# A change to a kernel

A Trainium2 kernel in Tile. Each change is traced through the code before it is run; then its result is given, and at the end why.

## The inputs

From the reference program:

~~~python
D_MODEL = 1024
BATCH = 1
SEQ = 512
DEPTH = 1
HEAD_DIM = 64
SWA_HEADS = 8
SWA_KV_HEADS = 2
SWA_WINDOW = 128
SB_HEADS = 8
BLOCK = 128
SWA_Q = SWA_HEADS * HEAD_DIM
SWA_KV = SWA_KV_HEADS * HEAD_DIM
SB_W = SB_HEADS * HEAD_DIM
MIX_WIDTH = SWA_Q + SB_W
IN_COLS = SWA_Q + 2 * SWA_KV + 3 * SB_W
PEER_HEADS = 8
PEER_KEY_DIM = 256
PEER_N_KEYS = 128
PEER_N_EXPERTS = PEER_N_KEYS * PEER_N_KEYS
PEER_TOPK = 16
PEER_BLOCK = 128
DEEPNORM_ALPHA = (2.0 * DEPTH) ** 0.25
DEEPNORM_BETA = (8.0 * DEPTH) ** -0.25
LN_EPS = 1e-5
kernel_name = "hybrid_swa_stickbreak_peer_deepnorm_adaln"
_first_inputs = setup_inputs
_narrow_inputs = setup_inputs
~~~

The reference program's inputs, by name, type and shape:

~~~text
x: float32 [1, 512, 1024]
c: float32 [1, 1024]
w_ada: float32 [1, 1024, 6144]
b_ada: float32 [1, 6144]
w_in: float32 [1, 1024, 2304]
swa_sinks: float32 [1, 8]
group_norm_a: float32 [1, 512]
group_norm_b: float32 [1, 512]
w_out: float32 [1, 1024, 1024]
ln1_g: float32 [1, 1024]
ln1_b: float32 [1, 1024]
peer_w_q: float32 [1, 1024, 2048]
peer_sub_keys: float32 [1, 8, 2, 128, 128]
peer_u: float32 [1, 16384, 1024]
peer_v: float32 [1, 16384, 1024]
ln2_g: float32 [1, 1024]
ln2_b: float32 [1, 1024]
~~~

## The kernel

This version passes the check below.

~~~python
import math
from contextlib import ExitStack
import concourse.bass as bass
import concourse.tile as tile
from concourse import mybir
from concourse._compat import with_exitstack
F32 = mybir.dt.float32
F32R = mybir.dt.float32r
BF16 = mybir.dt.bfloat16
I32 = mybir.dt.int32
U32 = mybir.dt.uint32
AF = mybir.ActivationFunctionType
OP = mybir.AluOpType
AX = mybir.AxisListType
PSUM = bass.MemoryType.PSUM
DRAM = bass.MemoryType.DRAM
P = 128
D = 1024
DC = 8
S = 512
TB = 4
HD = 64
NH = 8
NK = 128
TOPK = 16
NHP = 16
EPS = 1e-5
ALPHA = 2.0 ** 0.25
NEG = -1e30
LOWEST = -3.0e38
ND = 384
TG = 32
NTG = ND // TG
LOOK = 32
WR = 4
RING = 4
UNITS_A = 236
EARLY = 2
LATE = 5
LAST = 120
CW = 80
STAIR = [(0, 1, 16, 0), (1, 1, 8, 16), (2, 1, 5, 24), (3, 1, 4, 32),
         (4, 1, 3, 40), (5, 3, 2, 48), (8, 8, 1, 72)]
def _d(nc, name, ap, eng=None):
    pass
@with_exitstack
def tile_block(ctx, tc, xr, xT, ccol, wada, bcol, brow, wqk, wv, sinks, gncol, wout,
               ln1c, ln1r, wq, keys, u_rows, uT, v_rows, ln2r, out):
    nc = tc.nc
    V, A, G, T = nc.vector, nc.scalar, nc.gpsimd, nc.tensor
    const = ctx.enter_context(tc.tile_pool(name="const", bufs=1))
    keep = ctx.enter_context(tc.tile_pool(name="keep", bufs=1))
    dram = ctx.enter_context(tc.tile_pool(name="dram", bufs=1, space=DRAM))
    wsp = ctx.enter_context(tc.tile_pool(name="wsp", bufs=2))
    small = ctx.enter_context(tc.tile_pool(name="small", bufs=2))
    A.preload_act_table_set("natural_log_exp_and_others")
    x1_d = dram.tile([S, D], F32, name="x1_d")
    w_d = dram.tile([NTG, P, NK * TG], F32, name="w_d")
    ones = const.tile([P, P], F32, name="ones")
    V.memset(ones, 1.0)
    ident = const.tile([P, P], F32, name="ident")
    G.affine_select(out=ident, in_=ones, pattern=[[1, P]], compare_op=OP.is_equal, fill=0.0,
                    base=0, channel_multiplier=-1)
    iota = const.tile([P, NK], F32, name="iota")
    G.iota(iota, pattern=[[1, NK]], base=0, channel_multiplier=0, allow_small_or_imprecise_dtypes=True)
    iota16 = const.tile([P, P, TOPK], BF16, name="iota16")
    G.iota(iota16, pattern=[[0, P], [1, TOPK]], base=0, channel_multiplier=0, allow_small_or_imprecise_dtypes=True)
    gate2 = keep.tile([P, D], F32, name="gate2")
    def split(src, hi, lo, eng=None):
        A.activation(hi, src, AF.Copy)
        (eng or V).tensor_tensor(lo, src, hi.bitcast(F32), op=OP.subtract)
    def load_split(src, shape, tag, pool, eng=None, rawtag=None, rawbufs=None):
        raw = pool.tile(shape, F32, name=f"{tag}raw", tag=rawtag or f"{tag}raw", bufs=rawbufs)
        nc.sync.dma_start(raw, src)
        hi = pool.tile(shape, F32R, name=f"{tag}hi", tag=f"{tag}hi")
        lo = pool.tile(shape, F32R, name=f"{tag}lo", tag=f"{tag}lo")
        split(raw, hi, lo, eng)
        return hi, lo
    def rsqrt(y, var, tmp):
        v, t = tmp
        V.tensor_scalar(v, var, EPS, None, op0=OP.add)
        A.activation(y, v, AF.Ln)
        A.activation(y, y, AF.Exp, scale=-0.5)
        V.tensor_tensor(t, y, y, op=OP.mult)
        V.tensor_tensor(t, t, v, op=OP.mult)
        V.tensor_scalar(t, t, -0.5, 1.5, op0=OP.mult, op1=OP.add)
        V.tensor_tensor(y, y, t, op=OP.mult)
    def layer_norm_core(r, xn, pool, nm, eng=None):
        st = pool.tile([P, 2, 6], F32, name=f"{nm}st")
        for i in range(2):
            V.bn_stats(out=st[:, i, :], in_=r[:, i * 512:(i + 1) * 512])
        mv = pool.tile([P, 2], F32, name=f"{nm}mv")
        V.bn_aggr(out=mv, in_=st)
        rs = pool.tile([P, 1], F32, name=f"{nm}rs")
        tm = pool.tile([P, 2], F32, name=f"{nm}tm")
        rsqrt(rs, mv[:, 1:2], [tm[:, 0:1], tm[:, 1:2]])
        if eng is None:
            V.tensor_scalar(xn, r, mv[:, 0:1], rs, op0=OP.subtract, op1=OP.mult)
        else:
            nb = pool.tile([P, 1], F32, name=f"{nm}nb")
            V.scalar_tensor_tensor(nb, mv[:, 0:1], -1.0, rs, op0=OP.mult, op1=OP.mult)
            A.activation(xn, r, AF.Identity, scale=rs, bias=nb)
    with ExitStack() as front:
        fc = front.enter_context(tc.tile_pool(name="fc", bufs=1, side="right", reuse_waits="tile"))
        fa_cm = tc.tile_pool(name="fa", bufs=2, side="right")
        fa = fa_cm.__enter__()
        fw_cm = tc.tile_pool(name="fw", bufs=2)
        fw = fw_cm.__enter__()
        ps_cm = tc.tile_pool(name="psf", bufs=2, space=PSUM)
        ps = ps_cm.__enter__()
        cc = fc.tile([P, DC], F32, name="cc")
        nc.sync.dma_start(cc, ccol)
        bc = fc.tile([P, 48], F32, name="bc")
        nc.sync.dma_start(bc, bcol)
        silu = fc.tile([P, DC], F32, name="silu")
        A.activation(silu, cc, AF.Exp, scale=-1.0)
        V.tensor_scalar(silu, silu, 1.0, None, op0=OP.add)
        V.reciprocal(silu, silu)
        V.tensor_tensor(silu, silu, cc, op=OP.mult)
        adac = fc.tile([P, 48], F32, name="adac")
        def ada_acc(g):
            acc = fa.tile([P, D], F32, name="acc")
            for q in range(4):
                w = fa.tile([P, 2, D], F32, name="wa", tag="big", bufs=4)
                nc.sync.dma_start(w, wada[g, :, q * 2 * D:(q + 1) * 2 * D].rearrange("p (c n) -> p c n", c=2))
                for i in range(2):
                    dc = q * 2 + i
                    if dc == 0:
                        V.tensor_scalar(acc, w[:, i], silu[:, 0:1], None, op0=OP.mult)
                    else:
                        V.scalar_tensor_tensor(acc, w[:, i], silu[:, dc:dc + 1], acc, op0=OP.mult, op1=OP.add)
            return acc
        def ada_cols(g):
            acc = ada_acc(g)
            p = ps.tile([P, 512], F32, name="adap", tag="m", bufs=1)
            for dc in range(DC):
                T.matmul(p[:, dc:dc + 1], acc[:, dc * P:(dc + 1) * P], ones[:, 0:1], start=True, stop=True,
                         skip_group_check=True)
            V.tensor_tensor(adac[:, g * 8:g * 8 + 8], p[:, :DC], bc[:, g * 8:g * 8 + 8], op=OP.add)
        def ada_rows(g, dst, i):
            acc = ada_acc(g)
            bb = fa.tile([P, D], F32, name="bb", bufs=1)
            nc.sync.dma_start(bb, brow[i:i + 1, :].to_broadcast([P, D]))
            for h in range(2):
                p = ps.tile([P, 512], F32, name="adap", tag="m", bufs=1)
                T.matmul(p, ones, acc[:, h * 512:(h + 1) * 512], start=True, stop=True)
                V.tensor_tensor(dst[:, h * 512:(h + 1) * 512], p, bb[:, h * 512:(h + 1) * 512], op=OP.add)
        def load_w_in(i):
            return load_split(wqk[i].rearrange("p (c n) -> p c n", c=DC), [P, DC, P], "u", wsp)
        hhi = fc.tile([P, DC, S], F32R, name="hhi")
        hlo = fc.tile([P, DC, S], F32R, name="hlo")
        ada_cols(0)
        ada_cols(1)
        oT = fw.tile([P, DC, S], F32, name="oT", bufs=1)
        xts = []
        for dc in range(DC):
            xt = oT[:, dc]
            nc.sync.dma_start(xt, xT[:, dc * S:(dc + 1) * S])
            xts.append(xt)
        w0, w1 = load_w_in(0), load_w_in(1)
        sc1 = fc.tile([P, DC], F32, name="sc1")
        V.tensor_scalar(sc1, adac[:, 8:16], 1.0, None, op0=OP.add)
        for dc in range(DC):
            xt = xts[dc]
            if dc % 2:
                A.activation(xt, xt, AF.Identity, scale=sc1[:, dc:dc + 1], bias=adac[:, dc:dc + 1])
            else:
                V.tensor_scalar(xt, xt, sc1[:, dc:dc + 1], adac[:, dc:dc + 1], op0=OP.mult, op1=OP.add)
            split(xt, hhi[:, dc], hlo[:, dc])
        def proj_chunk(i, nm, w=None):
            hi, lo = w or load_w_in(i)
            p = ps.tile([P, S], F32, name="pj", tag="m", bufs=1)
            for dc in range(DC):
                for n, (a, b) in enumerate(((hi, hhi), (hi, hlo), (lo, hhi))):
                    T.matmul(p, a[:, dc], b[:, dc], start=(dc == 0 and n == 0), stop=(dc == DC - 1 and n == 2))
            o = fw.tile([P, S], F32, name=nm, tag=nm)
            A.activation(o, p, AF.Copy, scale=0.125 if nm[0] == "q" else 1.0)
            return o
        vr = fw.tile([P, TB, 640], F32, name="vr", bufs=1)
        def proj_v():
            for half in range(2):
                raw = fa.tile([P, DC, 320], F32, name="vwraw", tag="big", bufs=4)
                nc.sync.dma_start(raw, wv[:, half].rearrange("p (c n) -> p c n", c=DC))
                hi = fa.tile([P, DC, 320], F32R, name="vwhi", tag="big", bufs=4)
                lo = fa.tile([P, DC, 320], F32R, name="vwlo", tag="big", bufs=4)
                split(raw, hi, lo)
                for tb in range(TB):
                    p = ps.tile([P, S], F32, name="pj", tag="m", bufs=1)
                    t = slice(tb * P, (tb + 1) * P)
                    for dc in range(DC):
                        for n, (a, b) in enumerate(((hhi, hi), (hhi, lo), (hlo, hi))):
                            T.matmul(p[:, :320], a[:, dc, t], b[:, dc], start=(dc == 0 and n == 0),
                                     stop=(dc == DC - 1 and n == 2))
                    A.activation(vr[:, tb, half * 320:(half + 1) * 320], p[:, :320], AF.Copy)
        negtri = fw.tile([P, P], F32, name="negtri", bufs=1)
        negone = fw.tile([P, P], F32, name="negone", bufs=1)
        V.memset(negone, -1.0)
        G.affine_select(out=negtri, in_=negone, pattern=[[-1, P]], compare_op=OP.is_ge, fill=0.0,
                        base=0, channel_multiplier=1)
        ZO = {0: 0, 1: 512, 3: 896, 2: 1024}
        ZW = 1280
        def causal(t):
            v3 = t.rearrange("p (a b) -> p a b", b=512)[:, :, :P] if t.shape[1] % 512 == 0 else None
            assert v3 is not None
            G.affine_select(out=v3, in_=v3, pattern=[[0, 3], [1, P]], compare_op=OP.is_gt, fill=0.0,
                            base=0, channel_multiplier=-1)
            G.affine_select(out=t[:, 896:1024], in_=t[:, 896:1024], pattern=[[1, P]], compare_op=OP.is_gt, fill=0.0,
                            base=0, channel_multiplier=-1)
        gn = fc.tile([P, DC], F32, name="gn")
        nc.sync.dma_start(gn, gncol)
        def finish_o(o, c):
            A.activation(oT[:, c], o, AF.Copy, scale=gn[:, c:c + 1])
            g = c // 4
            if c % 4 == 0:
                A.activation(sqa[:, g], o, AF.Square)
                return
            sq = fw.tile([P, S], F32, name="sq", bufs=1)
            A.activation(sq, o, AF.Square)
            G.tensor_tensor(sqa[:, g], sqa[:, g], sq, op=OP.add)
        sqa = fw.tile([P, 2, S], F32, name="sqa", bufs=1)
        def sb_pair(j, qt, kt):
            o = ps.tile([P, S], F32, name="oacc", tag="o")
            for r in range(2):
                rs = slice(r * HD, (r + 1) * HD)
                z = ps.tile([P, 1536], F32, name="z", tag="z", bufs=1)
                for kb in range(TB):
                    n = S - kb * P
                    T.matmul(z[:, ZO[kb]:ZO[kb] + n], kt[rs, kb * P:(kb + 1) * P], qt[rs, kb * P:],
                             start=(kb != 3), stop=False, skip_group_check=True)
                e = fw.tile([P, 1536], F32, name="e", bufs=3)
                A.activation(e[:, :ZW], z[:, :ZW], AF.Abs)
                A.activation(e[:, :ZW], e[:, :ZW], AF.Exp, scale=-1.0)
                A.activation(e[:, :ZW], e[:, :ZW], AF.Ln, bias=1.0)
                sp = e
                V.scalar_tensor_tensor(sp[:, :ZW], z[:, :ZW], 0.0, e[:, :ZW], op0=OP.max, op1=OP.add)
                causal(sp)
                su = fw.tile([P, 256], F32, name="su", bufs=1)
                V.tensor_tensor(su, sp[:, 640:896], sp[:, 1024:1280], op=OP.add)
                V.tensor_tensor(su[:, P:], su[:, P:], sp[:, 896:1024], op=OP.add)
                for kb in range(TB):
                    n = S - kb * P
                    T.matmul(z[:, ZO[kb]:ZO[kb] + n], negtri, sp[:, ZO[kb]:ZO[kb] + n], start=False,
                             stop=(kb == 3), skip_group_check=True)
                    if kb == 0:
                        T.matmul(z[:, 128:256], negone, sp[:, 512:640], start=False, stop=False, skip_group_check=True)
                        T.matmul(z[:, 256:512], negone, su, start=False, stop=False, skip_group_check=True)
                        continue
                    for k2 in range(kb + 1, TB):
                        n2 = S - k2 * P
                        T.matmul(z[:, ZO[kb] + n - n2:ZO[kb] + n], negone, sp[:, ZO[k2]:ZO[k2] + n2],
                                 start=False, stop=(k2 == 3), skip_group_check=True)
                a = e
                A.activation(a[:, :ZW], z[:, :ZW], AF.Exp)
                causal(a)
                h = 2 * j + r
                for kb in range(TB):
                    n = S - kb * P
                    T.matmul(o[rs, kb * P:], vr[:, kb, 128 + h * HD:128 + (h + 1) * HD], a[:, ZO[kb]:ZO[kb] + n],
                             start=(kb == 0), stop=(kb == 3), skip_group_check=True)
            finish_o(o, 4 + j)
        sink = fw.tile([P, NH], F32, name="sink", bufs=1)
        nc.sync.dma_start(sink, sinks.to_broadcast([P, NH]))
        dist = fw.tile([P, 2 * P], F32, name="dist", bufs=1)
        G.iota(dist, pattern=[[-1, 2 * P]], base=P, channel_multiplier=1, allow_small_or_imprecise_dtypes=True)
        def swa_pair(j, qt, kt):
            prs = fw.tile([P, TB, 2, 2 * P], F32, name="prs", bufs=1)
            nm = small.tile([P, TB, 2], F32, name="nm")
            den = small.tile([P, TB, 2], F32, name="den")
            bias = fw.tile([P, 2, 2 * P], F32, name="bias", bufs=1)
            for r in range(2):
                h = j + 4 * r
                V.tensor_scalar(bias[:, r], dist, -(2.0 ** (-(h + 1.0))), None, op0=OP.mult)
            for keep_op, base, cm, st in ((OP.is_ge, P, 1, -1), (OP.is_gt, 0, -1, 1)):
                G.affine_select(out=bias, in_=bias, pattern=[[0, 2], [st, 2 * P]], compare_op=keep_op, fill=NEG,
                                base=base, channel_multiplier=cm)
            for qh in range(2):
                for r in range(2):
                    h = j + 4 * r
                    rs = slice(r * HD, (r + 1) * HD)
                    z = ps.tile([P, 2, 2 * P], F32, name="zs", tag="s")
                    for q2 in range(2):
                        qb = 2 * qh + q2
                        k0 = P if qb == 0 else 0
                        T.matmul(z[:, q2, k0:], qt[rs, qb * P:(qb + 1) * P],
                                 kt[rs, (qb - 1) * P + k0:(qb + 1) * P], start=True, stop=True, skip_group_check=True)
                    for q2 in range(2):
                        qb = 2 * qh + q2
                        k0 = P if qb == 0 else 0
                        V.tensor_tensor_reduce(out=prs[:, qb, r, k0:], in0=z[:, q2, k0:], in1=bias[:, r, k0:],
                                               scale=1.0, scalar=sink[:, h:h + 1], op0=OP.add, op1=OP.max,
                                               accum_out=nm[:, qb, r:r + 1])
            V.tensor_scalar(nm, nm, -1.0, None, op0=OP.mult)
            es = small.tile([P, TB, 2], F32, name="es")
            for r in range(2):
                h = j + 4 * r
                V.tensor_scalar(es[:, :, r], nm[:, :, r], sink[:, h:h + 1], None, op0=OP.add)
            A.activation(es, es, AF.Exp)
            for qb in range(TB):
                k0 = P if qb == 0 else 0
                for r in range(2):
                    A.activation(prs[:, qb, r, k0:], prs[:, qb, r, k0:], AF.Exp, bias=nm[:, qb, r:r + 1],
                                 accum_out=den[:, qb, r:r + 1])
            V.tensor_tensor(den, den, es, op=OP.add)
            V.reciprocal(den, den)
            for qb in range(TB):
                k0 = P if qb == 0 else 0
                for r in range(2):
                    V.tensor_scalar(prs[:, qb, r, k0:], prs[:, qb, r, k0:], den[:, qb, r:r + 1], None, op0=OP.mult)
            o = ps.tile([P, S], F32, name="oacc", tag="o")
            for r in range(2):
                blocks = [(qb, kb) for qb in range(TB) for kb in ((qb - 1, qb) if qb else (qb,))]
                for n0 in (0, 4):
                    part = blocks[n0:n0 + 4]
                    w = len(part) * P
                    pt = ps.tile([P, 512], F32, name="pt", tag="s")
                    for n, (qb, kb) in enumerate(part):
                        c0 = P if kb == qb else 0
                        T.transpose(pt[:, n * P:(n + 1) * P], prs[:, qb, r, c0:c0 + P], ident)
                    pts = fw.tile([P, 512], F32, name="pts")
                    A.activation(pts[:, :w], pt[:, :w], AF.Copy)
                    for n, (qb, kb) in enumerate(part):
                        T.matmul(o[r * HD:(r + 1) * HD, qb * P:(qb + 1) * P], vr[:, kb, r * HD:(r + 1) * HD],
                                 pts[:, n * P:(n + 1) * P], start=(n == 0 and n0 == 0), stop=(n0 == 4 and n == 2),
                                 skip_group_check=True)
            finish_o(o, j)
        gate1 = fc.tile([P, D], F32, name="gate1")
        q0, k0 = proj_chunk(0, "q", w0), proj_chunk(1, "k", w1)
        proj_v()
        ka, qa = proj_chunk(8, "ka"), proj_chunk(9, "qa")
        for j in range(4):
            sb_pair(j, q0, k0)
            if j < 3:
                q0, k0 = proj_chunk(2 * j + 2, "q"), proj_chunk(2 * j + 3, "k")
            swa_pair(j, qa, ka)
            if j < 3:
                qa = proj_chunk(10 + j, "qa")
            if j == 0:
                ada_rows(2, gate1, 0)
            elif j == 1:
                ada_cols(3)
            elif j == 2:
                ada_cols(4)
                ada_rows(5, gate2, 1)
                fa_cm.__exit__(None, None, None)
                fwo = front.enter_context(tc.tile_pool(name="fwo", bufs=1, side="right", reuse_waits="tile"))
        _d(nc, "adac", adac[:, 0:16])
        _d(nc, "gate1", gate1)
        _d(nc, "gate2", gate2)
        _d(nc, "vr", vr)
        _d(nc, "oT", oT)
        ohi, olo = hhi, hlo
        rst = fc.tile([P, 2, TB], F32, name="rst")
        rtm = fc.tile([P, 2, 2, TB], F32, name="rtm")
        p = ps.tile([P, S], F32, name="ssp", tag="m", bufs=1)
        for g in range(2):
            for tb in range(TB):
                T.matmul(p[:, 4 * g + tb:4 * g + tb + 1], sqa[:, g, tb * P:(tb + 1) * P], ones[:, 0:1], start=True,
                         stop=True, skip_group_check=True)
        A.activation(rst, p[:, :2 * TB].rearrange("p (g t) -> p g t", g=2), AF.Copy, scale=1.0 / 512)
        rsqrt(rst, rst, [rtm[:, 0], rtm[:, 1]])
        wo = [None] * DC
        def load_wo(c, pool):
            raw = wsp.tile([P, D], F32, name="uraw", tag="uraw")
            nc.sync.dma_start(raw, wout[c])
            wo[c] = (pool.tile([P, D], F32R, name=f"wohi{c}"), pool.tile([P, D], F32R, name=f"wolo{c}"))
            split(raw, *wo[c])
        ORDER = (4, 5, 6, 7, 0, 1, 2, 3)
        for c in ORDER[:6]:
            load_wo(c, fwo)
        for c in ORDER:
            split(oT[:, c], ohi[:, c], olo[:, c])
        ps_cm.__exit__(None, None, None)
        ps = front.enter_context(tc.tile_pool(name="psc", bufs=3, space=PSUM, reuse_waits="tile"))
        fw_cm.__exit__(None, None, None)
        hk = ctx.enter_context(tc.tile_pool(name="hk", bufs=1, reuse_waits="tile"))
        fo = front.enter_context(tc.tile_pool(name="fo", bufs=1, side="right", reuse_waits="tile"))
        for c in ORDER[6:]:
            load_wo(c, fo)
        h2hi = hk.tile([P, DC, S], F32R, name="h2hi")
        h2lo = hk.tile([P, DC, S], F32R, name="h2lo")
        h2row = hk.tile([P, D], F32, name="h2row")
        lng = fo.tile([P, D], F32, name="lng")
        nc.sync.dma_start(lng, ln1r[0:1, :].to_broadcast([P, D]))
        lnb = fo.tile([P, D], F32, name="lnb")
        nc.sync.dma_start(lnb, ln1r[1:2, :].to_broadcast([P, D]))
        l1c = fo.tile([P, 2 * DC], F32, name="l1c")
        nc.sync.dma_start(l1c, ln1c)
        sc2 = fo.tile([P, DC], F32, name="sc2")
        V.tensor_scalar(sc2, adac[:, 32:40], 1.0, None, op0=OP.add)
        ca = fo.tile([P, DC], F32, name="ca")
        cb = fo.tile([P, DC], F32, name="cb")
        V.tensor_tensor(ca, l1c[:, :DC], sc2, op=OP.mult)
        V.tensor_tensor(cb, l1c[:, DC:], sc2, op=OP.mult)
        V.tensor_tensor(cb, cb, adac[:, 24:32], op=OP.add)
        for tb in (1, 2, 3, 0):
            t = slice(tb * P, (tb + 1) * P)
            zg = [ps.tile([P, D], F32, name="zm") for _ in range(2)]
            for n_c, c in enumerate(ORDER):
                hi, lo = wo[c]
                for h in range(2):
                    d = slice(h * 512, (h + 1) * 512)
                    for n, (a, b) in enumerate(((ohi, hi), (ohi, lo), (olo, hi))):
                        T.matmul(zg[n_c // 4][:, d], a[:, c, t], b[:, d], start=(n_c % 4 == 0 and n == 0),
                                 stop=(n_c % 4 == 3 and n == 2), skip_group_check=True)
            xrow = fo.tile([P, D], F32, name="xrow", bufs=2)
            nc.sync.dma_start(xrow, xr[t, :])
            r = fo.tile([P, D], F32, name="r", bufs=2)
            A.activation(r, zg[0], AF.Copy, scale=rst[:, 1, tb:tb + 1])
            V.scalar_tensor_tensor(r, zg[1], rst[:, 0, tb:tb + 1], r, op0=OP.mult, op1=OP.add)
            V.tensor_tensor(r, r, gate1, op=OP.mult)
            V.scalar_tensor_tensor(r, xrow, ALPHA, r, op0=OP.mult, op1=OP.add)
            layer_norm_core(r, r, small, "l1")
            x1 = fo.tile([P, D], F32, name="x1")
            G.tensor_tensor(x1, r, lng, op=OP.mult)
            G.tensor_tensor(x1, x1, lnb, op=OP.add)
            nc.sync.dma_start(x1_d[t, :], x1)
            zt = ps.tile([P, D], F32, name="zt", bufs=1)
            h2 = fo.tile([P, DC, P], F32, name="h2")
            for c in range(DC):
                T.transpose(zt[:, c * P:(c + 1) * P], r[:, c * P:(c + 1) * P], ident)
            for c in range(DC):
                if c % 2:
                    A.activation(h2[:, c], zt[:, c * P:(c + 1) * P], AF.Identity, scale=ca[:, c:c + 1],
                                 bias=cb[:, c:c + 1])
                else:
                    V.tensor_scalar(h2[:, c], zt[:, c * P:(c + 1) * P], ca[:, c:c + 1], cb[:, c:c + 1],
                                    op0=OP.mult, op1=OP.add)
            split(h2, h2hi[:, :, t], h2lo[:, :, t])
            if tb == 0:
                zr = ps.tile([P, D], F32, name="zr", tag="zt", bufs=1)
                for c in range(DC):
                    T.transpose(zr[:, c * P:(c + 1) * P], h2[:, c], ident)
                A.activation(h2row, zr[:, :D], AF.Copy)
        _d(nc, "h2row", h2row)
        _d(nc, "h2hi", h2hi.bitcast(F32))
    mid = ctx.enter_context(tc.tile_pool(name="mid", bufs=1, reuse_waits="tile"))
    ring = ctx.enter_context(tc.tile_pool(name="ring", bufs=LOOK, reuse_waits="tile"))
    ps = ctx.enter_context(tc.tile_pool(name="psm", bufs=1, space=PSUM, reuse_waits="tile"))
    idx = mid.tile([P, P], I32, name="idx")
    hd = mid.tile([P, P], F32, name="hd")
    cf = mid.tile([P, P], F32, name="cf")
    g0k = mid.tile([P, P], F32, name="g0k")
    y0 = mid.tile([P, D], F32, name="y0")
    mw_cm = tc.tile_pool(name="mw", bufs=2, reuse_waits="tile")
    mw = mw_cm.__enter__()
    def bank(tag, nm, shape=(P, 512), bufs=None):
        return ps.tile(list(shape), F32, name=nm, tag=tag, bufs=bufs)
    kt = mw.tile([P, NHP, NK], F32, name="kt", tag="stage", bufs=2)
    nc.sync.dma_start(kt, keys.rearrange("p (a n) -> p a n", a=NHP))
    tsv = mw.tile([P, TB, NHP, TOPK], F32, name="tsv", bufs=1)
    tsi = mw.tile([P, TB, NHP, TOPK], U32, name="tsi", bufs=1)
    bsv = mw.tile([P, TB, NH, TOPK], F32, name="bsv", bufs=1)
    bsp = mw.tile([P, TB, NH, TOPK], U32, name="bsp", bufs=1)
    def top16(src, scratch, vals, idx):
        V.max(out=vals[:, 0:8], in_=src)
        V.max_index(out=idx[:, 0:8], in_max=vals[:, 0:8], in_values=src)
        V.match_replace(out=scratch, in_to_replace=vals[:, 0:8], in_values=src, imm_value=LOWEST)
        V.max(out=vals[:, 8:16], in_=scratch)
        V.max_index(out=idx[:, 8:16], in_max=vals[:, 8:16], in_values=scratch)
    stash = {}
    def u_slot(s):
        hi, lo = load_split(uT[s].rearrange("p (c n) -> p c n", c=DC), [P, DC, P], "u", wsp, G)
        p = bank("h", "ph", bufs=2)
        for dc in range(DC):
            for n, (a, b) in enumerate(((hi, h2hi), (hi, h2lo), (lo, h2hi))):
                T.matmul(p[:, :ND], a[:, dc], b[:, dc, P:], start=(dc == 0 and n == 0),
                         stop=(dc == DC - 1 and n == 2))
        st = ring.tile([P, ND], F32, name="stash")
        A.activation(st, p[:, :ND], AF.Gelu_apprx_tanh)
        stash[s] = st
    for s in range(EARLY):
        u_slot(s)
    for hp in range(NHP):
        hi, lo = load_split(wq[hp].rearrange("p (c n) -> p c n", c=DC), [P, DC, P], "u", wsp, G)
        p = bank("h", "pq", bufs=2)
        for dc in range(DC):
            for n, (a, b) in enumerate(((hi, h2hi), (hi, h2lo), (lo, h2hi))):
                T.matmul(p, a[:, dc], b[:, dc], start=(dc == 0 and n == 0), stop=(dc == DC - 1 and n == 2))
        qt = mw.tile([P, S], F32, name="qt")
        A.activation(qt, p, AF.Copy)
        p2 = bank(f"y{hp % 2}", "psc")
        for tb in range(TB):
            T.matmul(p2[:, tb * P:(tb + 1) * P], qt[:, tb * P:(tb + 1) * P], kt[:, hp], start=True, stop=True,
                     skip_group_check=True)
        sc = mw.tile([P, TB, NK], F32, name="sc")
        A.activation(sc, p2.rearrange("p (a n) -> p a n", a=TB), AF.Copy)
        for tb in range(TB):
            scr = mw.tile([P, NK], F32, name="scr")
            top16(sc[:, tb], scr, tsv[:, tb, hp], tsi[:, tb, hp])
        if hp % 2:
            h = hp // 2
            cand = mw.tile([P, TB, CW], F32, name="cand")
            G.memset(cand, LOWEST)
            for a, na, nb, o in STAIR:
                st = 8 if na == 3 else nb
                c = cand[:, :, o:o + na * st].rearrange("p t (a b) -> p t a b", b=st)[:, :, :, :nb]
                V.tensor_tensor(c, tsv[:, :, hp - 1, a:a + na, None].to_broadcast([P, TB, na, nb]),
                                tsv[:, :, hp, None, 0:nb].to_broadcast([P, TB, na, nb]), op=OP.add)
            for tb in range(TB):
                scr = mw.tile([P, CW], F32, name="scr2")
                top16(cand[:, tb], scr, bsv[:, tb, h], bsp[:, tb, h])
    def lookup(dst, sel, table):
        oh = mw.tile([P, P, TOPK], BF16, name="oh", bufs=1)
        V.tensor_tensor(oh, iota16, sel[:, :, None].to_broadcast([P, P, TOPK]), op=OP.is_equal)
        o4 = oh.rearrange("p (h k) a -> p h k a", h=NH)
        V.tensor_tensor(o4, o4, table[:, :, None, :].to_broadcast([P, NH, TOPK, TOPK]), op=OP.mult)
        w = TOPK // 2
        while w >= 1:
            o = oh[:, :, :w] if w > 1 else dst[:, :, None]
            V.tensor_tensor(o, oh[:, :, :w], oh[:, :, w:2 * w], op=OP.add)
            w //= 2
    gall = mw.tile([P, TB, NH, TOPK], F32, name="gall", bufs=1)
    V.tensor_tensor(gall, bsv, bsv[:, :, :, 0:1].to_broadcast([P, TB, NH, TOPK]), op=OP.subtract)
    A.activation(gall, gall, AF.Exp)
    def level2(tb):
        pos = bsp[:, tb].rearrange("p h k -> p (h k)")
        tmp = lambda nm, dt=F32: mw.tile([P, P], dt, name=nm, bufs=1)
        pf, m1, m2, mk, d = tmp("pf"), tmp("m1"), tmp("m2"), tmp("mk"), tmp("d")
        mi, bi = tmp("mi", U32), tmp("bi", U32)
        ab = mw.tile([P, 2, P], BF16, name="ab")
        V.tensor_copy(pf, pos)
        V.tensor_scalar(m1, pf, 16.0, None, op0=OP.is_ge)
        V.tensor_scalar(m2, pf, 72.0, None, op0=OP.is_ge)
        V.tensor_scalar(mk, m1, -8.0, 15.0, op0=OP.mult, op1=OP.add)
        V.scalar_tensor_tensor(mi, m2, -7.0, mk, op0=OP.mult, op1=OP.add)
        V.tensor_tensor(bi, pos, mi, op=OP.bitwise_and)
        V.tensor_copy(ab[:, 1], bi)
        V.tensor_tensor(d, pf, ab[:, 1], op=OP.subtract)
        V.tensor_scalar(mk, m2, 0.875, 0.125, op0=OP.mult, op1=OP.add)
        V.tensor_tensor(d, d, mk, op=OP.mult)
        V.tensor_tensor(d, d, m1, op=OP.subtract)
        V.scalar_tensor_tensor(ab[:, 0], m2, -63.0, d, op0=OP.mult, op1=OP.add)
        tib = mw.tile([P, NHP, TOPK], BF16, name="tib")
        V.tensor_copy(tib, tsi[:, tb])
        tb4 = tib.rearrange("p (h e) k -> p h e k", e=2)
        i1 = mw.tile([P, P], F32, name="i1")
        i2 = mw.tile([P, P], F32, name="i2")
        lookup(i1, ab[:, 0], tb4[:, :, 0])
        lookup(i2, ab[:, 1], tb4[:, :, 1])
        g = gall[:, tb]
        gs = mw.tile([P, NH], F32, name="gs")
        V.tensor_reduce(gs, g, axis=AX.X, op=OP.add)
        V.reciprocal(gs, gs)
        V.tensor_tensor(g, g, gs[:, :, None].to_broadcast([P, NH, TOPK]), op=OP.mult)
        _d(nc, f"i1_{tb}", i1)
        _d(nc, f"i2_{tb}", i2)
        _d(nc, f"g_{tb}", g)
        return i1, i2, g.rearrange("p h k -> p (h k)")
    groups = ND // 4
    for tb in range(1, TB):
        i1, i2, g = level2(tb)
        p = bank(f"y{tb % 2}", "ptr")
        tr = mw.tile([P, 4, P], F32, name="tr")
        for n, t in enumerate((i1, i2, g)):
            T.transpose(p[:, n * P:(n + 1) * P], t, ident)
        A.activation(tr[:, 0:3], p[:, :384].rearrange("p (a n) -> p a n", a=3), AF.Copy)
        A.activation(tr[:, 3], p[:, P:2 * P], AF.Copy, scale=-1.0)
        for tq in range(4):
            tg = (tb - 1) * 4 + tq
            stage = mw.tile([P, NK, TG], F32, name="stage", tag="stage", bufs=2)
            for t4 in range(TG // 4):
                p = bank(f"y{2 + t4 % 4}", "pw")
                t = tq * TG + t4 * 4
                o1 = mw.tile([P, 4, NK], F32, name="o1", bufs=2)
                oa = mw.tile([P, 2, NK], F32, name="oa", bufs=2)
                op = mw.tile([P, 2, NK], F32, name="op", bufs=2)
                od = mw.tile([P, NK], F32, name="od", bufs=2)
                na = 2 - t4 % 2
                o2 = [oa[:, k] for k in range(na)] + [op[:, k] for k in range(3 - na)] + [od]
                for k in range(4):
                    V.tensor_scalar(o1[:, k], iota, tr[:, 0, t + k:t + k + 1], tr[:, 2, t + k:t + k + 1],
                                    op0=OP.is_equal, op1=OP.mult)
                    if k < na:
                        A.activation(o2[k], iota, AF.Abs, bias=tr[:, 3, t + k:t + k + 1])
                    else:
                        (V if k == 3 else G).tensor_scalar(o2[k], iota, tr[:, 1, t + k:t + k + 1], None,
                                                           op0=OP.is_equal)
                A.activation(oa[:, :na], oa[:, :na], AF.Relu, scale=-1.0, bias=1.0)
                for k in range(4):
                    T.matmul(p[:, k * P:(k + 1) * P], o2[k], o1[:, k], start=True, stop=True, skip_group_check=True)
                A.activation(stage[:, :, t4 * 4:t4 * 4 + 4], p.rearrange("p (k n) -> p n k", k=4), AF.Copy)
                n = (tg * TG) // 4 + t4 + 1
                while len(stash) < EARLY + n * (LOOK - EARLY - LATE) // groups:
                    u_slot(len(stash))
            nc.sync.dma_start(w_d[tg].rearrange("p (n t) -> p n t", t=TG), stage)
    i1, i2, g0 = level2(0)
    V.scalar_tensor_tensor(idx, i1, float(NK), i2, op0=OP.mult, op1=OP.add)
    V.tensor_copy(g0k, g0)
    mw_cm.__exit__(None, None, None)
    mw = ctx.enter_context(tc.tile_pool(name="mv", bufs=2, reuse_waits="tile"))
    def gather(rows, k):
        t = mw.tile([P, D], F32, name="gat", bufs=RING)
        G.indirect_dma_start(out=t, out_offset=None, in_=rows,
                             in_offset=bass.IndirectOffsetOnAxis(ap=idx[:, k:k + 1], axis=0))
        return t
    def unit(n):
        if n < P:
            t = gather(u_rows, n)
            scr = mw.tile([P, D], F32, name="gscr", bufs=1)
            V.tensor_tensor_reduce(out=scr, in0=t, in1=h2row, scale=1.0, scalar=0.0, op0=OP.mult, op1=OP.add,
                                   accum_out=hd[:, n:n + 1])
            return
        if n == P:
            A.activation(cf, hd, AF.Gelu_apprx_tanh)
            V.tensor_tensor(cf, cf, g0k, op=OP.mult)
        k = n - P
        t = gather(v_rows, k)
        if k == 0:
            V.tensor_scalar(y0, t, cf[:, 0:1], None, op0=OP.mult)
        else:
            V.scalar_tensor_tensor(y0, t, cf[:, k:k + 1], y0, op0=OP.mult, op1=OP.add)
    ybank = [[bank(f"y{2 * b + h}", f"yb{b}{h}") for h in range(2)] for b in range(3)]
    uraw, vraw, uop, vop, gop, wts = {}, {}, {}, {}, {}, {}
    def load_u(s):
        if s < NK:
            uraw[s] = wsp.tile([P, D], F32, name="uraw", tag="uraw")
            nc.sync.dma_start(uraw[s], uT[s])
    def load_v(i):
        if i < NK:
            vraw[i] = mw.tile([P, D], F32, name="vraw", bufs=3)
            nc.sync.dma_start(vraw[i], v_rows[i * P:(i + 1) * P, :])
    def load_w(c):
        if c < NK // WR:
            w = mw.tile([P, NTG, WR, TG], F32, name="wt")
            nc.sync.dma_start(w.rearrange("p g r t -> p g (r t)"),
                              w_d[:, :, c * WR * TG:(c + 1) * WR * TG].rearrange("g p n -> p g n"))
            wts[c] = w
    def hilo(pool, shape, nm):
        return (pool.tile(shape, F32R, name=f"{nm}hi", tag=f"{nm}hi"), pool.tile(shape, F32R, name=f"{nm}lo", tag=f"{nm}lo"))
    def prep(i, units):
        units = list(units)
        gs = None
        if i < NK:
            g = mw.tile([P, NTG, TG], F32, name="gt")
            V.tensor_tensor(g, stash.pop(i).rearrange("p (a t) -> p a t", t=TG), wts[i // WR][:, :, i % WR, :], op=OP.mult)
            g = g.rearrange("p a t -> p (a t)")
            gs = gop[i] = hilo(mw, [P, ND], "g")
            A.activation(gs[0], g, AF.Copy)
        s = i + LOOK
        if s < NK:
            r = uraw.pop(s).rearrange("p (c n) -> p c n", c=DC)
            uop[s] = hilo(wsp, [P, DC, P], "u")
            split(r, *uop[s])
        if gs:
            V.tensor_tensor(gs[1], g, gs[0].bitcast(F32), op=OP.subtract)
            vop[i] = hilo(mw, [P, D], "v")
            split(vraw.pop(i), *vop[i])
        for n in units:
            unit(n)
    def u_mm(s):
        hi, lo = uop.pop(s)
        p = bank("h", "ph", bufs=2)
        for dc in range(DC):
            for n, (a, b) in enumerate(((hi, h2hi), (hi, h2lo), (lo, h2hi))):
                T.matmul(p[:, :ND], a[:, dc], b[:, dc, P:], start=(dc == 0 and n == 0),
                         stop=(dc == DC - 1 and n == 2))
        stash[s] = ring.tile([P, ND], F32, name="stash")
        return p
    def v_mm(i):
        (hi, lo), (ghi, glo) = vop.pop(i), gop.pop(i)
        for b in range(3):
            t = slice(b * P, (b + 1) * P)
            for n, (x, y) in enumerate(((ghi, hi), (ghi, lo), (glo, hi))):
                for h in range(2):
                    T.matmul(ybank[b][h], x[:, t], y[:, h * 512:(h + 1) * 512], start=(i == 0 and n == 0),
                             stop=(i == NK - 1 and n == 2))
    def units_to(i):
        if i < NK - LOOK:
            return UNITS_A * (i + 1) // (NK - LOOK)
        return min(256, UNITS_A + (256 - UNITS_A) * (i + 1 - NK + LOOK) // (LAST + 1 - NK + LOOK))
    lng = mw.tile([P, D], F32, name="lng2", bufs=1)
    nc.sync.dma_start(lng, ln2r[0:1, :].to_broadcast([P, D]))
    lnb = mw.tile([P, D], F32, name="lnb2", bufs=1)
    nc.sync.dma_start(lnb, ln2r[1:2, :].to_broadcast([P, D]))
    def finish(tb):
        t = slice(tb * P, (tb + 1) * P)
        x1 = mw.tile([P, D], F32, name="x1b", tag="gat", bufs=RING)
        nc.sync.dma_start(x1, x1_d[t, :])
        r = mw.tile([P, D], F32, name="r2", tag="gat", bufs=RING)
        if tb == 0:
            V.tensor_tensor(r, y0, gate2, op=OP.mult)
        else:
            for h in range(2):
                d = slice(h * 512, (h + 1) * 512)
                V.tensor_tensor(r[:, d], ybank[tb - 1][h], gate2[:, d], op=OP.mult)
        V.scalar_tensor_tensor(r, x1, ALPHA, r, op0=OP.mult, op1=OP.add)
        layer_norm_core(r, r, small, "l2", A)
        e = V if tb > 1 else G
        e.tensor_tensor(r, r, lng, op=OP.mult)
        e.tensor_tensor(r, r, lnb, op=OP.add)
        nc.sync.dma_start(out[t, :], r)
    while len(stash) < LOOK:
        u_slot(len(stash))
    man = tc.manual_schedule()
    man.__enter__()
    load_w(0)
    load_u(LOOK)
    load_v(0)
    load_u(LOOK + 1)
    load_v(1)
    load_v(2)
    load_w(1)
    prep(0, [])
    done = 0
    for i in range(NK):
        load_u(i + LOOK + 2)
        load_v(i + 3)
        if i % WR == WR - 1:
            load_w(i // WR + 2)
        p = u_mm(i + LOOK) if i + LOOK < NK else None
        v_mm(i)
        want = units_to(i)
        prep(i + 1, range(done, want))
        done = want
        if p is not None:
            A.activation(stash[i + LOOK], p[:, :ND], AF.Gelu_apprx_tanh)
        if i == NK - LOOK + 1:
            A.preload_act_table_set("natural_log_exp_and_others")
        if i == LAST + 1:
            finish(0)
    man.__exit__(None, None, None)
    for tb in (1, 2, 3):
        finish(tb)
def _layouts(i):
    import numpy as np
    f = {k: np.asarray(a) for k, a in i.items()}
    cc = np.ascontiguousarray
    def chunks(w):
        n = w.shape[1] // P
        return cc(w.reshape(DC, P, n, P).transpose(2, 1, 0, 3)).reshape(n, P, DC * P)
    w_in = f["w_in"][0]
    qa, ka, va = w_in[:, :512], w_in[:, 512:640], w_in[:, 640:768]
    qb, kb, vb = w_in[:, 768:1280], w_in[:, 1280:1792], w_in[:, 1792:2304]
    order = [h for j in range(4) for h in (j, j + 4)]
    cols = np.concatenate([np.arange(h * HD, (h + 1) * HD) for h in order])
    pieces = []
    for j in range(4):
        pieces += [qb[:, j * P:(j + 1) * P], kb[:, j * P:(j + 1) * P]]
    pieces += [ka, qa[:, cols]]
    wv = np.concatenate([va, vb], 1)
    rows = np.concatenate([cols, np.arange(512, 1024)])
    gn = np.concatenate([f["group_norm_a"][0], f["group_norm_b"][0]])[rows]
    x = f["x"][0]
    u = f["peer_u"][0]
    return [
        ("xr", x),
        ("xT", x.T.reshape(DC, P, S).transpose(1, 0, 2).reshape(P, DC * S)),
        ("ccol", f["c"][0].reshape(DC, P).T),
        ("wada", f["w_ada"][0].reshape(DC, P, 6, D).transpose(2, 1, 0, 3).reshape(6, P, DC * D)),
        ("bcol", f["b_ada"][0].reshape(48, P).T),
        ("brow", f["b_ada"][0].reshape(6, D)[[2, 5]]),
        ("wqk", chunks(np.concatenate(pieces, 1))),
        ("wv", wv.reshape(DC, P, 2, 320).transpose(1, 2, 0, 3).reshape(P, 2, DC * 320)),
        ("sinks", f["swa_sinks"].reshape(1, NH)),
        ("gncol", gn.reshape(DC, P).T),
        ("wout", f["w_out"][0][rows].reshape(DC, P, D)),
        ("ln1c", np.concatenate([f["ln1_g"].reshape(DC, P).T, f["ln1_b"].reshape(DC, P).T], 1)),
        ("ln1r", np.concatenate([f["ln1_g"], f["ln1_b"]], 0)),
        ("wq", chunks(f["peer_w_q"][0])),
        ("keys", f["peer_sub_keys"][0].reshape(NHP, NK, P).transpose(2, 0, 1).reshape(P, NHP * NK)),
        ("u_rows", u),
        ("uT", u.reshape(NK, P, DC, P).transpose(0, 3, 2, 1).reshape(NK, P, DC * P)),
        ("v_rows", f["peer_v"][0]),
        ("ln2r", np.concatenate([f["ln2_g"], f["ln2_b"]], 0)),
    ]
def kernel(**inputs):
    import numpy as _np
    import concourse.bacc as _bacc
    import concourse.tile as _tile
    from concourse import mybir as _mybir
    from concourse.bass_utils import run_bass_kernel_spmd as _run
    nc = _bacc.Bacc("TRN2", target_bir_lowering=False, num_devices=1)
    arrays, args = {}, []
    for name, a in _layouts(inputs):
        a = _np.ascontiguousarray(a)
        arrays[f"in_{name}_dram"] = a
        args.append(nc.dram_tensor(f"in_{name}_dram", a.shape, _mybir.dt.from_np(a.dtype), kind="ExternalInput").ap())
    out = nc.dram_tensor("out_0_dram", (S, D), F32, kind="ExternalOutput").ap()
    args.append(out)
    with _tile.TileContext(nc) as tc:
        tile_block(tc, *args)
    r = _run(nc, [arrays], core_ids=[0])
    return r.results[0]["out_0_dram"].reshape(1, S, D)
~~~

## The check

Each version is built for the chip and then run in the instruction-level simulator with its race detector on. The run must end, and the outputs must be finite and agree with the reference within bounds. A version can fail by a data race, a semaphore race, a deadlock, NaN or inf, wrong values, a read of memory that it has not written, or a refusal by the build. The simulator fills memory that was never written with NaN and refuses most reads of bytes that still belong to an earlier tile. Tile gives a tile its slot at its first write; tiles of one tag take their slots in the order in which the code first writes them, while other ready work may be reordered; a deadlock over slots is found when the kernel is built. The race detector takes semaphore waits and drains, with what follows from them, as order. Queue order serves between TensorE's matmuls and transposes, except in the row-tile case below; on another engine it does not order a compute instruction's write after an earlier compute instruction's read, whatever the distance. It also counts as data races, when nothing orders them, two engines on one PSUM bank and 32-partition quadrant, reads included; two matmuls from different row tiles of one tiling mode into one bank and quadrant; and two Pool instructions in which different Q7 cores both read or both write the same 16 partitions, the cores being counted from each operand's start partition. A wait on an engine's compute instruction covers its earlier compute instructions. Most reads of SBUF or PSUM bytes last written under another tensor's name are refused, padding included.

## Change 1, to the kernel above

~~~diff
--- before.py
+++ after.py
@@ -325,24 +325,29 @@
             finish_o(o, j)
         gate1 = fc.tile([P, D], F32, name="gate1")
         q0, k0 = proj_chunk(0, "q", w0), proj_chunk(1, "k", w1)
+        with tc.high_priority():
+            sb_pair(0, q0, k0)
         proj_v()
+        q0, k0 = proj_chunk(2, "q"), proj_chunk(3, "k")
+        with tc.high_priority():
+            sb_pair(1, q0, k0)
+        ada_rows(2, gate1, 0)
+        q0, k0 = proj_chunk(4, "q"), proj_chunk(5, "k")
+        with tc.high_priority():
+            sb_pair(2, q0, k0)
         ka, qa = proj_chunk(8, "ka"), proj_chunk(9, "qa")
-        for j in range(4):
-            sb_pair(j, q0, k0)
-            if j < 3:
-                q0, k0 = proj_chunk(2 * j + 2, "q"), proj_chunk(2 * j + 3, "k")
+        swa_pair(0, qa, ka)
+        ada_cols(3)
+        q0, k0 = proj_chunk(6, "q"), proj_chunk(7, "k")
+        with tc.high_priority():
+            sb_pair(3, q0, k0)
+        ada_cols(4)
+        for j in range(1, 4):
+            qa = proj_chunk(9 + j, "qa")
             swa_pair(j, qa, ka)
-            if j < 3:
-                qa = proj_chunk(10 + j, "qa")
-            if j == 0:
-                ada_rows(2, gate1, 0)
-            elif j == 1:
-                ada_cols(3)
-            elif j == 2:
-                ada_cols(4)
-                ada_rows(5, gate2, 1)
-                fa_cm.__exit__(None, None, None)
-                fwo = front.enter_context(tc.tile_pool(name="fwo", bufs=1, side="right", reuse_waits="tile"))
+        ada_rows(5, gate2, 1)
+        fa_cm.__exit__(None, None, None)
+        fwo = front.enter_context(tc.tile_pool(name="fwo", bufs=1, side="right", reuse_waits="tile"))
         _d(nc, "adac", adac[:, 0:16])
         _d(nc, "gate1", gate1)
         _d(nc, "gate2", gate2)
~~~

### Trace

1. The diff, in its order.
- Hunk line a: `sb_pair(0, q0, k0)` is inserted inside `tc.high_priority()`, ahead of `proj_v()`. It touches PSUM tags "z" and "o", tiles e, su, sq, sqa, oT and vr.
- Hunk line b: chunks 2/3 are projected after `proj_v()`, then `sb_pair(1)`; tags "q", "k", "m", and "uraw", "uhi", "ulo" of wsp.
- Hunk line c: `ada_rows(2, gate1, 0)` moves up; tags "acc", "big", "bb", "m".
- Hunk line d: chunks 4/5, `sb_pair(2)`, then ka/qa (chunks 8, 9), `swa_pair(0)`, `ada_cols(3)`.
- Hunk line e: chunks 6/7, `sb_pair(3)`, `ada_cols(4)`.
- Hunk line f: loop j = 1..3 with `qa = proj_chunk(9 + j, "qa")` and `swa_pair(j, qa, ka)`.
- Hunk line g: `ada_rows(5, gate2, 1)`, exit of fa, opening of fwo, now after the loop. The old four-trip loop is removed.

2. Are the chunk numbers right for each pair? Originally q0/k0 come from chunks 0/1, then 2j+2 and 2j+3: 2/3, 4/5, 6/7. The new code gives 0/1, 2/3, 4/5, 6/7 to sb_pair 0, 1, 2, 3. For the other branch, qa was chunk 9, then 10+j for j = 0, 1, 2, that is 10, 11, 12. The new `9 + j` with j = 1, 2, 3 is 10, 11, 12. Each swa_pair(j) still receives the same chunk, and ka is chunk 8 throughout. This closes on the indices.

3. Which names does `sb_pair(0)` read, and are they written before it?
- kt and qt: written by `A.activation(o, p, AF.Copy, ...)` in proj_chunk(0) and proj_chunk(1), both ahead.
- negtri and negone: written by `V.memset(negone, -1.0)` and the affine_select, ahead.
- gn: `nc.sync.dma_start(gn, gncol)`, ahead.
- sqa: c = 4 + 0 = 4, so `c % 4 == 0` writes `sqa[:, 1]` first; the tile() call precedes it.
- oT[:, 4]: written by finish_o, after the earlier use as xt, whose reads in split are traced before.
- vr: needs its own step.

4. Who writes vr before `sb_pair(0)` reads it? The read is `T.matmul(o[rs, kb * P:], vr[:, kb, 128 + h * HD:128 + (h + 1) * HD], a[...])`. For j = 0, r = 0, h = 0 and kb = 0 it takes columns 128..191 of vr[:, 0]. For kb = 3 it takes the same columns of vr[:, 3]. For r = 1, h = 1 it takes columns 192..255. The only write of vr in the whole kernel is in proj_v: `A.activation(vr[:, tb, half * 320:(half + 1) * 320], p[:, :320], AF.Copy)`. With half = 0 it covers columns 0..319, which would hold the 128..255 that pair 0 needs.

5. Does the definition `def proj_v():` run the write earlier? No, a def only binds a name. `vr = fw.tile([P, TB, 640], F32, name="vr", bufs=1)` stands just before it and writes nothing. The single call is `proj_v()`, and in the changed text it stands after the `with tc.high_priority():` block. In the old text it stood before the loop that called sb_pair(0). So eight matmuls (2 values of r, 4 of kb) are traced on vr while no instruction has written it.

6. Could the scheduler still place proj_v's writes ahead of those reads? Dependencies come from the access history in code order. A read followed by a write is a write-after-read edge, so the Activation copies into vr must follow pair 0's matmuls. `tc.high_priority()` only raises the priority of the reads and cannot turn that edge around. No schedule allowed by the edges gives pair 0 the projected values. The suspicion is followed to the failure: the slot of vr has no bytes written under its name when the first `o` matmul reads it. As a slot is given at the first write, the read may even precede the slot. Either way it is a read of a tile that was never written.

7. Would sb_pair(1) have the same fault? It reads h = 2 and 3, columns 256..383, which span half 0 (256..319) and half 1 (320..383). Both halves are written by `proj_v()`, which is traced ahead of pair 1. This closes for pairs 1, 2 and 3, and for swa_pair, which reads columns 0..127.

8. Do the tags form a cycle over slots? Tag "m" has one slot; each pj, adap tile is filled, evacuated and finished before the next is written, and the later ones do not wait on an open one. Tag "o" has two slots; the order of first writes becomes sb0, sb1, sb2, swa0, sb3, swa1, swa2, swa3, each read by finish_o before any third one is required. Tags "q" and "k" have two slots: q(4) needs q(0) released, whose last reader is sb_pair(0)'s score matmul, issued earlier. For "qa" the two slots rotate over 9, 10, 11, 12, each released by its own swa_pair. No cycle found.

9. PSUM and SBUF space: the psf tags are unchanged: m one bank, o two, z three banks once, s two, eight banks in all. No new SBUF tile is added, and fwo still opens after fa exits. The region is the same, only later in code. ORDER's `load_wo` follows the opening of fwo, so its pool exists.

10. Does moving gate1, gate2 and adac break a reader? gate1 is read in the output phase, gate2 in finish, adac[:, 24:40] in sc2 and cb. The calls ada_rows(2), ada_cols(3), ada_cols(4) and ada_rows(5) all stand before those, and the fa tiles "big" are used before `fa_cm.__exit__`. Closed.

11. Accumulation of sqa: group 1 starts at c = 4 (sb 0) and adds 5, 6, 7; group 0 starts at c = 0 (swa 0) and adds 1, 2, 3. The initial write precedes each add. Closed.

12. Weighing: one fault is present on every schedule, the read of vr by `sb_pair(0)` ahead of the only call of `proj_v()`. Were the bytes fetched, the simulator's NaN fill would run through o into oT and sqa, but the unwritten read is met first. A small remaining chance is that the builder reports the missing slot as a refusal or deadlock of its own. The forecast is a read of memory that was never written.

Verdict before the run: it reads memory that it has not written, or goes out of bounds (chance of passing: 2 in 100).

### Result

The version read memory that it had not written, or went out of bounds.

~~~text
RuntimeError: Attempt to read data for sbuf tensor vr_206 (id: 35) accessed memory that's uninitialized
~~~

## Trying a fix

Steps 4 to 6 found this fault. The tensor vr_206 of the message is their vr, read by `sb_pair(0, q0, k0)` ahead of the only `proj_v()`; the number 206 and id 35 are only labels. A repair can put `proj_v()` before the first pair.

~~~diff
--- before.py
+++ after.py
@@ -326,7 +326,7 @@
         gate1 = fc.tile([P, D], F32, name="gate1")
         q0, k0 = proj_chunk(0, "q", w0), proj_chunk(1, "k", w1)
+        proj_v()
         with tc.high_priority():
             sb_pair(0, q0, k0)
-        proj_v()
         q0, k0 = proj_chunk(2, "q"), proj_chunk(3, "k")
         with tc.high_priority():
~~~

All eight `vr` copies, two halves by four blocks, now precede pair 0 in code, so its matmuls wait for them. High priority cannot cross those edges. The patch adds no tile and leaves the order within each of the tags "q", "k", "o" and "z" unchanged; on "m" only pair 0's position around the `pj` tiles moves, and it uses none. The remaining risk is a fault that the early stop hid, in the reordered ada calls. Chance of passing: 88 in 100.

The patched version passed the check.

The pass confirms that pair 0 lacked only an earlier call of `proj_v()`, and that the rest of the reordered schedule holds; the patched version was not run on a chip. The patch cures the fault. It gives up tracing pair 0 ahead of `proj_v()`, though its score matmuls need no `vr` and keep their priority. The try said that pair 0's matmuls wait for all eight copies, which is too wide: only its eight matmuls into `o` read `vr`, and they read columns 128 to 255, all written by the four copies of half 0. By the code, a place between the halves would therefore also serve (not run).

## Why change 1 failed

The deciding rule comes from the code and the stated check: a read takes what was written before it in traced order, and most reads of unwritten memory, this matmul's among them, are refused. Before the change, `proj_v()` stood ahead of the whole loop, so every pair read projected values.

A chip would be harmed too: the code gives pair 0 whatever bytes lie in that slot, so `oT[:, 4]` and `sqa[:, 1]` are wrong (not run).

The trace in hindsight. Step 4 decided it, and steps 5 and 6 closed the ways out.

Step 1 has one false detail: `sb_pair(0)` touches "tiles e, su, sq, sqa". For c = 4, `if c % 4 == 0:` returns before `sq` is allocated, so pair 0 touches no `sq`. Nothing rested on it.

Step 12 left open that the builder might report a refusal or deadlock; the result was an uninitialized read instead. The failing version ended before its outputs could be compared, so it did not test the accumulation claim of step 11. The patched version keeps those sums in the same order and passed, which bears out step 11 as well as steps 8 and 9.

To carry over. When a call is moved ahead of a producer, list every tile the moved body reads, including those captured by closure rather than passed as arguments, and find the call that writes each one. A priority block does not supply a missing earlier write.
